# A change to a kernel

A Trainium2 kernel in raw Bass. Each change is traced through the code before it is run; then its result is given, and at the end why.

## The inputs

From the reference program:

~~~python
D_MODEL = 1024
BATCH = 1
SEQ = 1024
DEPTH = 1
DEC_BATCH = 8
DEC_SEQ = 8
PAST_LEN = 2048
PAGE_SIZE = 128
N_HEADS = 8
HEAD_DIM = 64
N_KV_HEADS = 2
GROUP = N_HEADS // N_KV_HEADS
ATTN_WIDTH = N_HEADS * HEAD_DIM
KV_WIDTH = N_KV_HEADS * HEAD_DIM
WINDOW = 128
BLOCK = WINDOW
POOL_WIDTH = D_MODEL // 2
POOL_WINDOWS = (2, 4, 8, 16)
N_POOL_GROUPS = len(POOL_WINDOWS)
POOL_GROUP_WIDTH = POOL_WIDTH // N_POOL_GROUPS
POOL_STATE = max(POOL_WINDOWS) - 1
D_FF = 4 * D_MODEL
N_BUCKETS = 32
MAX_DISTANCE = 128
RMS_EPS = 1e-6
NEG_INF = -1e30
IN_WIDTH = ATTN_WIDTH + 2 * KV_WIDTH + POOL_WIDTH + 2 * D_MODEL
SPLITS = (ATTN_WIDTH, ATTN_WIDTH + KV_WIDTH, ATTN_WIDTH + 2 * KV_WIDTH,
          ATTN_WIDTH + 2 * KV_WIDTH + POOL_WIDTH,
          ATTN_WIDTH + 2 * KV_WIDTH + POOL_WIDTH + D_MODEL)
kernel_name = "hybrid_swa_sink_pool_gated_decode_step"
_drawn_inputs = setup_inputs
def setup_inputs(seed: int = 0) -> dict:
    key = jax.random.key(seed)
    ks = jax.random.split(key, 24)
    nrm = lambda k, shape, s: jax.random.normal(k, shape, jnp.float32) * s
    n_pages = PAST_LEN // PAGE_SIZE
    del n_pages
    return {
        "x_prompt": nrm(ks[0], (BATCH, SEQ, D_MODEL), 1.0),
        "x_sample": nrm(ks[1], (DEC_BATCH, DEC_SEQ, D_MODEL), 1.0),
        "cache_k_win": nrm(ks[2], (DEPTH, DEC_BATCH, WINDOW, N_KV_HEADS, HEAD_DIM), 1.0),
        "cache_v_win": nrm(ks[3], (DEPTH, DEC_BATCH, WINDOW, N_KV_HEADS, HEAD_DIM), 1.0),
        "state_pool": nrm(ks[4], (DEPTH, DEC_BATCH, POOL_STATE, POOL_WIDTH), 1.0),
        "norm_pre_mix": 1.0 + nrm(ks[5], (DEPTH, D_MODEL), 0.05),
        "norm_post_mix": 1.0 + nrm(ks[6], (DEPTH, D_MODEL), 0.05),
        "norm_pre_mlp": 1.0 + nrm(ks[7], (DEPTH, D_MODEL), 0.05),
        "norm_post_mlp": 1.0 + nrm(ks[8], (DEPTH, D_MODEL), 0.05),
        "w_in": nrm(ks[9], (DEPTH, D_MODEL, IN_WIDTH), D_MODEL ** -0.5),
        "b_in": nrm(ks[10], (DEPTH, IN_WIDTH), 0.02),
        "attn_sinks": nrm(ks[11], (DEPTH, N_HEADS), 0.5),
        "rel_bias_table": nrm(ks[12], (N_BUCKETS, N_HEADS), 0.5),
        "w_attn_up": nrm(ks[13], (DEPTH, ATTN_WIDTH, D_MODEL), ATTN_WIDTH ** -0.5),
        "w_pool_grp": nrm(ks[14], (DEPTH, N_POOL_GROUPS, POOL_GROUP_WIDTH, POOL_GROUP_WIDTH), POOL_GROUP_WIDTH ** -0.5),
        "pool_scale": 1.0 + nrm(ks[15], (DEPTH, POOL_WIDTH), 0.1),
        "w_pool_up": nrm(ks[16], (DEPTH, POOL_WIDTH, D_MODEL), POOL_WIDTH ** -0.5),
        "w_out": nrm(ks[17], (DEPTH, D_MODEL, D_MODEL), D_MODEL ** -0.5),
        "w_mlp_up": nrm(ks[18], (DEPTH, D_MODEL, D_FF), D_MODEL ** -0.5),
        "w_mlp_down": nrm(ks[19], (DEPTH, D_FF, D_MODEL), D_FF ** -0.5),
    }
def setup_inputs(seed=0):
    import zlib
    import numpy as np
    out = dict(_drawn_inputs(seed))
    spreads = {}
    factors = {'b_in': 2.69, 'attn_sinks': 8.0}
    for name, (base, spread) in spreads.items():
        noise = np.random.default_rng([zlib.crc32(name.encode()), seed]).standard_normal(out[name].shape)
        drawn = base * np.exp(spread * noise) if base else spread * noise
        out[name] = __import__('jax').numpy.asarray(drawn.astype(out[name].dtype))
    for name, factor in factors.items():
        out[name] = (out[name] * factor).astype(out[name].dtype)
    return out
~~~

## The kernel

This version passes the check below. Parts that the changes do not touch are left out, as marked.

~~~python
import math
from contextlib import ExitStack
import numpy as np
import concourse.bass as bass
from concourse import mybir
D = 1024
SEQ = 1024
NB_DEC, T_DEC = 8, 8
SROWS = NB_DEC * T_DEC
ROWS = SEQ + SROWS
P = 128
KD = D // P
HEADS, HD, KVH = 8, 64, 2
GRP = HEADS // KVH
KVW = KVH * HD
AW = HEADS * HD
WIN = 128
# ... lines 18 to 28 left out
NBLK = SEQ // P
RT = NBLK + 1
KXW = WIN + T_DEC
# ... lines 32 to 34 left out
SCALE = HD ** -0.5
U_K, U_V, U_Q, U_UP = 0, 1, 2, 6
# ... lines 37 to 47 left out
G_M = G_E + RT
UPS, DOWNS = NC_ * FB, RT
ORDER = [0, 1, 2, RT - 1, 3, 4, 5, 6, 7]
# ... lines 51 to 59 left out
    (5, 0), (5, 1), (6, 0), (3, 0), (6, 1), (3, 1), (7, 0), (7, 1), (5, 2), (5, 3), (6, 2), (3, 2), (6, 3), (3, 3),
    (7, 2), (7, 3), "sample"])}
W_COPIED = {m: i for i, m in enumerate([
    (1, 0), (1, 1), (2, 0), (2, 1), (1, 2), (4, 0), (4, 1), (1, 3), (2, 2), (2, 3), (4, 2), (4, 3)])}
N_DONE, N_ADD, N_COPY, N_TMP = len(W_DONE), len(W_ADDED), len(W_COPIED), 4
W_A21, W_A11, W_A22, W_A12, W_S1, W_S2, W_S3, W_S4 = range(8)
W_B12, W_B11, W_B21, W_B22, W_T1, W_T2, W_T3, W_T4 = range(8)
W_TERMS = {1: (W_A11, W_B11), 2: (W_A12, W_B21), 3: (W_S4, W_B22), 4: (W_A22, W_T4), 5: (W_S1, W_T1), 6: (W_S2, W_T2),
           7: (W_S3, W_T3)}
W_LO = {0: 0, 1: 1, 2: 2, "sample": 3, 3: 4}
NVEC = 62
O_GAIN = NVEC * P
# ... lines 72 to 78 stand in the diff
    return [(0, 0), (1, 0), (0, 1), (2, 0), (1, 1), (2, 1)] if j == 0 else [(c, x) for c in range(NC_) for x in range(2)]
# ... lines 80 to 87 stand in the diff
        return "A"
    if g < G_D + 12:
        return "D"
    return "A" if (g - G_D) % 12 < 6 else "D"
FREED = []
_n = {"A": 0, "D": 0}
for _g in range(G_E):
    _e = group_reader(_g)
    _n[_e] += 1
    FREED.append((_e, _n[_e]))
A0, D0 = _n["A"], _n["D"]
def unit_end(n):
    if n < U_D:
        return g_in(n, 2) + 1
    j, x = divmod(n - U_D, 3)
    return g_gate(j, x, 2) + 1 if x < 2 else g_mix(j, 2, 1) + 1
A_UNITS = 4 * GRP + 1
A_STEPS = A_UNITS + 2
FILL = NC_ * (U_D - U_Q - 1)
assert FILL == A_STEPS + 2
def filler(i):
    return U_Q + 1 + i // NC_, i % NC_
def build(nc, I, O):
# ... lines 111 to 113 left out
    with ctx:
        T = ROWS * 4
        def at(name, shape, off, dt=f32):
            return nc.alloc_sbuf_tensor_at(name, shape, dt, offset=16512 + off)
        XN, R16, R24, R32 = 0, 16 * T, 24 * T, 32 * T
        A1 = R16 + 19584
        A2 = R32 + 18432
        A3 = 40 * T
        CON = A3 + 8704
        RING = CON + 5472
        xn = at("xn", [P, 2, KD, ROWS], XN, f32r)
        xrow = at("xrow", [P, NBLK, D], R24)
        xrow_s = at("xrow_s", [SROWS, D], A2 + 5120)
        xsq = at("xsq", [P, D], A2)
        rs = at("rs", [P, RT], A2 + 4608)
        ss = at("ss", [P, RT], RING - 64)
# ... lines 130 to 137 stand in the diff
        wgrp = at("wgrp", [P, PT_, P], A1 + 10240)
        bias_s = at("bias_s", [P, KVH, KXW + 1], A1 + 12288)
        stat = at("stat", [P, 7, 4, 4], A1 + 13408)
        tails = at("tails", [P, PT_, PSTATE + SROWS], A1 + 13856)
        qo = at("qo", [P, 2, GRP, ROWS], R24, f32r)
        kk = at("kk", [P, 2, ROWS], R32, f32r)
        vT = at("vT", [P, ROWS], R32 + 2 * T)
        vnew = at("vnew", [T_DEC, NB_DEC, KVW], R32 + 2 * T)
        vr = at("vr", [P, NBLK, KVW], R32 + 3 * T)
        kf = at("kf", [P, WIN + SROWS], R32 + 3 * T + 4096)
        vlast = at("vlast", [P, KVW], R32 + 3 * T + 4096)
# ... lines 149 to 155 left out
        kxT = at("kxT", [P, NB_DEC, KXW], A3)
        qs = at("qs", [P, NB_DEC, GRP, T_DEC], A3 + 4352)
        src_s = at("src_s", [32, KVH, KXW + 1], A3 + 5376)
        perm_s = at("perm_s", [32, P], A3 + 6496)
# ... lines 160 to 165 left out
        mix = at("mix", [P, KD, ROWS], R16)
        wo = at("wo", [P, KD, 2, D], R24, f32r)
        xr = at("xr", [P, 2, D], R16)
        h = at("h", [P, 3, D], R16 + 8192)
        n2 = at("n2", [P, 2, D], R16 + 20480)
        g1 = at("g1", [P, D], R16 + 28672)
        rstat = at("rstat", [P, 4, RT], R16 + 34304)
        fold = at("fold", [P, SROWS], R16 + 34464)
# ... lines 174 to 181 left out
        acc = at("acc", [P, NBLK, D], R16)
        acc_s = at("acc_s", [P, D], CON + 1312)
        fa = [at("fa0", [P, 384], R16 + 32768), at("fa1", [P, 384], R32 + 32768)]
# ... lines 185 to 193 left out
        hb = at("hb", [P, RT, D], XN)
        fg = at("fg", [P, 2, D], XN + 36864)
        ysq = at("ysq", [P, D], XN + 45056)
        ident = at("ident", [P, P], CON)
        earlier = at("earlier", [P, P], CON + 512)
        vec = at("vec", [P, 64], CON + 1024)
        sink = at("sink", [P, HEADS], CON + 1280)
# ... lines 201 to 204 left out
        ps = ctx.enter_context(nc.psum_tensor("ps", [P, 8, 512], f32))
        h_dram = nc.dram_tensor("residual_rows", [RT, P, D], f32).ap()
        bias_dram = nc.dram_tensor("bias_by_distance", [HEADS, 2, FY], f32).ap()
        def packed(offset, *dims):
            steps = [math.prod(dims[i + 1:]) for i in range(len(dims))]
            return bass.AP(tensor=I["vectors"].tensor, offset=offset, ap=[[st, n] for st, n in zip(steps, dims)])
# ... lines 211 to 215 left out
        x_in = [sem(f"x_in{i}") for i in range(RT)]
        gbc_in, vec_in, tab_in, kc_in, st_in = (sem(n) for n in ("gbc_in", "vec_in", "tab_in", "kc_in", "st_in"))
        late_in, src_in, rev_in, brow_out = (sem(n) for n in ("late_in", "src_in", "rev_in", "brow_out"))
        eps_set, ident_set, zeroed, consts = (sem(n) for n in ("eps_set", "ident_set", "zeroed", "consts"))
        x_ss, x_sd, x_rs, x_n, x_t, x_hi, x_lo = (sem("x_" + n) for n in ("ss", "sd", "rs", "n", "t", "hi", "lo"))
        brow_p, brow_r, g_p = (sem(n) for n in ("brow_p", "brow_r", "gain_p"))
        sb_p, pads = (sem(n) for n in ("sb_p", "pads"))
        v_diff, p_one = sem("v_diff"), sem("p_one")
        v_t, v_r, vn_r, ko_r, kf_r, in_hi = (sem(n) for n in ("v_t", "v_r", "vn_r", "ko_r", "kf_r", "in_hi"))
# ... lines 225 to 236 left out
        hb_in = [sem(f"hb_in{i}") for i in range(RT)]
# ... lines 238 to 240 left out
        wd_in, wd_sum, wd_hi, wd_lo = (sem("wd_" + n) for n in ("in", "sum", "hi", "lo"))
# ... lines 242 to 246 left out
        def bank_of(g):
            return g % 2 if g < G_GATE0 else g % 4
        def before_in_bank(g):
            q = g - 1
            while q >= 0 and bank_of(q) != bank_of(g):
                q -= 1
            return q
        def slot(n):
            if U_E < n < U_M:
                s, i = wo, n - U_E
            elif n >= U_M:
# ... lines 258 to 265 stand in the diff
            if n > U_E:
                return G_E
            return unit_end(n - 2) if n >= 2 else 0
        def up_done(i):
            return G_M + i + 1
        def down_done(p):
            return G_M + UPS + p + 1
        def up_at(j, c):
            return NC_ * j + c
        def lanes(r):
            return slice(0, P if r < NBLK else SROWS)
# ... lines 277 to 286 left out
        def vcol(n):
            return {U_K: GRP, U_V: GRP + 1}.get(n, n - U_Q if n < U_UP else n)
# ... lines 289 to 298 left out
        def keys(u, x):
            if u == A_UNITS - 1:
                return 0, KXW
# ... lines 302 to 307 left out
                return qo[:, part, u // 4, c0:c0 + 2 * P], ps[:, 6, 0:2 * P]
            dst = qo[:, part, :, SEQ:ROWS].rearrange("p i (b t) -> p i b t", t=T_DEC)
            src = ps[:, 6, 0:2 * P].rearrange("p (b i t) -> p i b t", b=NB_DEC, i=GRP)
            return dst, src
        @block.sync
        def _(sp):
            def unit(n, s):
                sp.dma_start(raw[:, s, :], I["weights"][n]).then_inc(raw_in[s], 16)
            def x_load(r):
                if r < NBLK:
                    sp.dma_start(xrow[:, r, :], I["x_prompt"][0, r * P:(r + 1) * P, :]).then_inc(x_in[r], 16)
# ... lines 319 to 325 stand in the diff
            sp.dma_start(table[:, :], I["rel_bias_table"]).then_inc(tab_in, 16)
            sp.dma_start(onehot[:, :, :], I["bucket_onehot"]).then_inc(tab_in, 16)
            x_load(3)
            unit(U_V, 1)
            sp.dma_start(vec[:, 0:62], packed(0, P, NVEC)).then_inc(vec_in, 16)
            for r in range(4, RT):
                x_load(r)
            with sp.Fori(1, (U_W + 2) // 2) as pair:
                for s in range(2):
                    sp.wait_ge(w_lo, pair * 2 + (s - 1))
                    unit(pair * 2 + s, s)
            def wino_loads(w):
                for s in range(2):
                    sp.dma_start(wdf[:, 2 * s:2 * s + 2, :].rearrange("p a n -> p (a n)"),
                                 I["weights"][w * 2 + (U_DN + s)]).then_inc(wd_in, 16)
                for s in range(2):
                    sp.wait_ge(w_lo, w * 2 + (U_W + 2 + s - 1))
                    unit(w * 2 + (U_W + 2 + s), s)
            sp.wait_ge(es_p, 1)
            wino_loads(0)
            with sp.Fori(1, N_WINO) as w:
                sp.wait_ge(w_done, w * N_DONE)
                wino_loads(w)
            for n in range(U_L + 2, U_DN):
                sp.wait_ge(w_lo, n - 1)
                unit(n, n % 2)
            for i, p in enumerate(Y_SEQ[:-1]):
                r = ORDER[p]
                sp.wait_ge(y_r, i + 1)
                if r < NBLK:
                    sp.dma_start(O["y_prompt"][0, r * P:(r + 1) * P, :], hb[:, r, :]).then_inc(y_out, 16)
                else:
                    sp.dma_start(O["y_sample"].rearrange("b t n -> (b t) n"), hb[0:SROWS, r, :]).then_inc(y_out, 16)
            r = ORDER[-1]
            sp.wait_ge(y_early, 1)
            sp.dma_start(O["y_prompt"][0, r * P:(r + 1) * P, 0:512], hb[:, r, 0:512]).then_inc(y_out, 16)
            sp.wait_ge(y_out, 16 * (RT + 1))
        @block.gpsimd
        def _(pool):
            pool.memset(eps, EPS).then_inc(eps_set, 1)
            pool.memset(ident[:, :], 0.0).then_inc(zeroed, 1)
            pool.wait_ge(zeroed, 1)
            pool.affine_select(out=ident[:, :], in_=ident[:, :], compare_op=ALU.not_equal, fill=1.0,
                               base=0, pattern=[[-1, P]], channel_multiplier=1).then_inc(ident_set, 1)
            pool.memset(one_row[:, :], 1.0).then_inc(consts, 1)
# ... lines 371 to 375 left out
            pool.dma_start(sink[:, :], I["attn_sinks"].to_broadcast([P, HEADS])).then_inc(src_in, 16)
            pool.dma_start(perm_s[:, :], I["query_perm"]).then_inc(src_in, 16)
            pool.dma_start(src_s[:, :, KXW:KXW + 1], I["sink_rows"].unsqueeze(2), allow_slow_non_contiguous=True)\
                .then_inc(src_in, 16)
# ... lines 380 to 382 left out
            for r in range(RT):
# ... lines 384 to 386 left out
            for i in range(GRP):
                pool.dma_start(src_s[T_DEC * i:T_DEC * (i + 1), :, 0:KXW], bass.AP(
                    tensor=bias_dram.tensor, offset=2 * FY * i + WIN - T_DEC,
                    ap=[[1, T_DEC], [2 * FY * GRP, KVH], [1, KXW]])).then_inc(src_in, 16)
            pool.dma_start(ups[:, :, :, 0:PSTATE], packed(O_STATE, P, PT_, NB_DEC, PSTATE)).then_inc(st_in, 16)
            pool.dma_start(kxT[:, :, 0:WIN], packed(O_K, P, NB_DEC, WIN)).then_inc(kc_in, 16)
            pool.dma_start(vcache[:, :, :], I["cache_v_win"][0].rearrange("b s g d -> s b (g d)")).then_inc(late_in, 16)
            pool.dma_start(wgrp[:, :, :], I["w_pool_grp"][0].rearrange("t c d -> c t d")).then_inc(late_in, 16)
            pool.dma_start(inv_cnt[:, :, :].rearrange("p t n -> p (t n)"),
                           I["inv_count"].to_broadcast([P, PT_ * 16])).then_inc(late_in, 16)
            for src, dst in (("cache_k_win", "k_win_sample"), ("cache_v_win", "v_win_sample")):
                pool.dma_start(O[dst][0, :, 0:WIN - T_DEC].rearrange("b s g d -> b (s g d)"),
# ... lines 399 to 406 stand in the diff
            pool.wait_ge(ko_r, 3)
            pool.dma_start(O["v_win_prompt"][0, 0].rearrange("s g d -> s (g d)"), vlast[:, :]).then_inc(rows_out, 16)
            pool.wait_ge(vn_r, 1)
            pool.dma_start(O["v_win_sample"][0, :, WIN - T_DEC:WIN].rearrange("b t g d -> t b (g d)"),
                           vnew[:, :, :]).then_inc(rows_out, 16)
            steps = [0]
            def chained(ins):
                steps[0] += 1
                ins.then_inc(pl, 1)
                pool.wait_ge(pl, steps[0])
            def window(src, scratch, w, width, at_col):
                span, cur, n, i = 1, src, width + w - 1, 0
                base = at_col - (w - 1)
                while span < w:
                    n -= span
                    chained(pool.tensor_tensor(scratch[i % 2](0, n), cur(base + span, n), cur(base, n), ALU.add))
# ... lines 423 to 431 left out
            for t in range(PT_):
                w = 2 ** (t + 1)
                for c, (c0, width) in enumerate(CH):
                    width = min(width, SEQ - c0)
                    pool.wait_ge(freed["A"], FREED[g_in(U_UP + t, c)][1])
                    s = window(lambda a, n: upp[:, t, a:a + n], row, w, width, PSTATE + c0)
                    first = 16 if c0 == 0 else 0
                    if first:
                        chained(pool.tensor_tensor(s(0, first), s(0, first), inv_cnt[:, t, :], ALU.mult))
                    chained(pool.tensor_scalar(s(first, width - first), s(first, width - first), 1.0 / w, None, ALU.mult))
                    chained(pool.tensor_tensor(upp[:, t, c0:c0 + width], s(0, width),
                                               upp[:, t, PSTATE + c0:PSTATE + c0 + width], ALU.subtract))
                chained(pool.tensor_copy(tails[:, t, 0:PSTATE], upp[:, t, SEQ:SEQ + PSTATE]))
                chained(pool.tensor_copy(tails[:, t, PSTATE:].rearrange("p (b s) -> p b s", s=T_DEC),
                                         ups[:, t, :, PSTATE:]))
                s = window(lambda a, n: ups[:, t, :, a:a + n], per_seq, w, T_DEC, PSTATE)
                chained(pool.tensor_scalar(s(0, T_DEC), s(0, T_DEC), 1.0 / w, None, ALU.mult))
                x = ups[:, t, :, PSTATE:]
                chained(pool.tensor_tensor(x, s(0, T_DEC), x, ALU.subtract))
# ... lines 451 to 457 left out
            def x_row(r):
                src = I["x_prompt"][0, r * P:(r + 1) * P, :] if r < NBLK else I["x_sample"].rearrange("b t n -> (b t) n")
# ... lines 460 to 466 left out
            for r in range(RT):
                pool.wait_ge(h_r, r + 1)
                pool.dma_start(h_dram[r, lanes(r), :], h[lanes(r), r % 3, :]).then_inc(h_out[r % 3], 16)
                if r + 2 < RT:
# ... lines 471 to 524 left out
        def _(act):
            def split(n):
                act.wait_ge(raw_in[n % 2], 16 * (n // 2 + 1))
                if slot_free(n):
                    act.wait_ge(done, slot_free(n))
                act.activation(slot(n)[0], raw[:, n % 2, :], ACT.Copy).then_inc(w_hi, 1)
            def x_stats(r):
                n = P if r < NBLK else SROWS
                src = xrow[:, r, :] if r < NBLK else xrow_s[:, :]
                act.wait_ge(x_in[r], 16)
                act.wait_ge(x_sd, r + 1)
                act.activation(xsq[0:n, :], src, ACT.Square, accum_out=ss[0:n, r:r + 1]).then_inc(x_ss, 1)
                act.wait_ge(x_ss, r + 1)
                act.activation(rs[0:n, r:r + 1], ss[0:n, r:r + 1], ACT.Sqrt, bias=eps[0:n], scale=1.0 / D).then_inc(x_sd, 1)
            def x_high(r):
                n = P if r < NBLK else SROWS
                act.wait_ge(x_t, r + 1)
                src = ps[:, 2 + 2 * (r % 2):4 + 2 * (r % 2), :].rearrange("p a (k n) -> p (a k) n", n=P)
                act.activation(xn[:, 0, :, r * P:r * P + n], src[:, :, 0:n], ACT.Copy).then_inc(x_hi, 1)
            def in_group(n, c):
                g = g_in(n, c)
                c0, w = CH[c]
                b = vec[:, vcol(n):vcol(n) + 1]
                act.wait_ge(done, g + 1)
                src = ps[:, bank_of(g), 0:w]
                if n == U_V:
                    m = min(w, SEQ - c0)
                    one = act.activation(vT[:, c0:c0 + m].rearrange("p (b n) -> p b n", n=P)[:, :, ::-1],
                                         src[:, 0:m].rearrange("p (b n) -> p b n", n=P), ACT.Identity, bias=b)
                    if w > m:
                        act.activation(vT[:, SEQ:], src[:, m:w], ACT.Identity, bias=b)
                        one = act.activation(vf[:, :], src[:, m - WIN:m], ACT.Identity, bias=b)
                    one.then_inc(freed["A"], 1)
                elif n >= U_UP:
                    t = n - U_UP
                    np_ = min(w, SEQ - c0)
                    one = act.activation(upp[:, t, PSTATE + c0:PSTATE + c0 + np_], src[:, 0:np_], ACT.Identity, bias=b)
                    if w > np_:
                        one = act.activation(ups[:, t, :, PSTATE:],
                                             src[:, np_:w].rearrange("p (b s) -> p b s", s=T_DEC), ACT.Identity, bias=b)
                    one.then_inc(freed["A"], 1)
# ... lines 566 to 571 stand in the diff
            x_stats(0)
            x_stats(1)
            x_stats(2)
            x_high(0)
            split(U_K)
            x_high(1)
            x_high(2)
# ... lines 579 to 612 stand in the diff
                u = s
                if u < A_UNITS:
                    act.wait_ge(stats, u + 1)
                    act.activation(stat[:, ES, u % 4, :], stat[:, DD, u % 4, :], ACT.Exp, scale=SCALE)
                    for x in range(4):
                        k0, kw = keys(u, x)
                        p_ = pr[:, u % 2, x, k0:k0 + kw]
                        one = act.activation(p_, p_, ACT.Exp, bias=stat[:, NM, u % 4, x:x + 1], scale=SCALE,
                                             accum_out=stat[:, LL, u % 4, x:x + 1])
                    one.then_inc(expd, 1)
                n, c = filler(s + 1)
                if n == U_UP and c == 0:
                    act.wait_ge(pads, 1)
                in_group(n, c)
                if c == 0:
                    split(n + 1)
# ... lines 629 to 640 left out
            in_group(*filler(FILL - 1))
            def gate(j, x, c):
# ... lines 643 to 648 left out
                if c == 0:
                    split(U_D + 3 * j + x + 1)
# ... lines 651 to 663 left out
            for j in range(KD):
# ... lines 665 to 668 left out
                if j + 1 < KD:
                    act.wait_ge(done, g_mix(j, 0, 1) + 1)
                    split(U_D + 3 * j + 3)
            for c in range(NC_):
                act.wait_ge(mixed, 3 * (KD - 1))
                act.activation(xn[:, 0, 0:KD - 1, cs(c)], mix[:, 0:KD - 1, cs(c)], ACT.Copy).then_inc(m_hi, 1)
                if c == 0:
                    split(U_E)
                if c == 1:
                    split(U_E + 1)
# ... lines 679 to 715 left out
            for e in range(2, KD):
                split(U_E + e)
            split(U_M)
# ... lines 719 to 745 left out
            act.activation(two(s_both[:, :]), ps[:, pair(RT - 1), :], ACT.Copy).then_inc(es_c, 1)
# ... lines 747 to 806 left out
            split(U_M + 1)
# ... lines 808 to 850 left out
            r, n = ORDER[-1], RT - 1
# ... lines 852 to 855 left out
            act.wait_ge(freed["D"], D0 + RT)
# ... lines 857 to 860 left out
            act.wait_ge(y_r, RT)
            act.dma_start(O["y_prompt"][0, r * P:(r + 1) * P, 512:], hb[:, r, 512:]).then_inc(y_out, 16)
        @block.vector
        def _(dve):
            def lo(n):
                dve.wait_ge(w_hi, n + 1)
                hi_, lo_ = slot(n)
                dve.tensor_tensor(lo_, raw[:, n % 2, :], hi_.bitcast(f32), ALU.subtract).then_inc(w_lo, 1)
            steps = [0]
            def chained(ins):
                steps[0] += 1
                ins.then_inc(dvs, 1)
                dve.wait_ge(dvs, steps[0])
            def x_scale(r):
                n = P if r < NBLK else SROWS
                x = xrow[:, r, :] if r < NBLK else xrow_s[:, :]
                dve.wait_ge(x_sd, r + 2)
                dve.reciprocal(rs[0:n, r:r + 1], rs[0:n, r:r + 1]).then_inc(x_rs, 1)
                dve.wait_ge(x_rs, r + 1)
                dve.scalar_tensor_tensor(out=two(x), in0=two(x), scalar=rs[0:n, r:r + 1], in1=ps[0:n, 6:8, :],
                                         op0=ALU.mult, op1=ALU.mult).then_inc(x_n, 1)
            def x_low(r):
                n = P if r < NBLK else SROWS
                dve.wait_ge(x_hi, r + 1)
                src = ps[:, 2 + 2 * (r % 2):4 + 2 * (r % 2), :].rearrange("p a (k n) -> p (a k) n", n=P)
                dve.tensor_tensor(xn[:, 1, :, r * P:r * P + n], src[:, :, 0:n],
                                  xn[:, 0, :, r * P:r * P + n].bitcast(f32), ALU.subtract).then_inc(x_lo, 1)
            his = [0]
            def in_group(n, c):
                g = g_in(n, c)
                w = CH[c][1]
                b = vec[:, vcol(n):vcol(n) + 1]
                if n == U_V or n >= U_UP:
                    return
                his[0] += 1
                if his[0] == 1:
                    dve.wait_ge(vec_in, 16)
                dve.wait_ge(in_hi, his[0])
                src = ps[:, bank_of(g), 0:w]
                dst = kk if n == U_K else qo[:, :, n - U_Q, :]
                if c == NC_ - 1:
                    new = src[:, w - SROWS:w]
                    if n == U_K:
                        dve.tensor_scalar(kf[:, :], src[:, w - SROWS - WIN:w], b, None, ALU.add).then_inc(kf_r, 1)
                        dve.tensor_scalar(kxT[:, :, WIN:], new.rearrange("p (b s) -> p b s", s=T_DEC), b, None, ALU.add)
                    else:
                        dve.tensor_scalar(qs[:, :, n - U_Q, :], new.rearrange("p (b s) -> p b s", s=T_DEC), b, None, ALU.add)
                dve.scalar_tensor_tensor(out=dst[:, 1, cs(c)], in0=src, scalar=b, in1=dst[:, 0, cs(c)].bitcast(f32),
                                         op0=ALU.add, op1=ALU.subtract).then_inc(freed["D"], 1)
            dve.wait_ge(g_p, 1)
            x_scale(0)
            x_scale(1)
            x_scale(2)
            x_low(0)
            lo(U_K)
            x_low(1)
            x_low(2)
            dve.wait_ge(brow_p, 1)
            dve.wait_ge(consts, 2)
            dve.tensor_scalar(brow[:, 0, WIN:2 * WIN], ps[0:HEADS, 1, 0:P], 1.0 / SCALE, None, ALU.mult)
            dve.tensor_scalar(brow[:, 1, WIN - 1:2 * WIN - 1], ps[0:HEADS, 1, P:2 * P], 1.0 / SCALE, None, ALU.mult)\
                .then_inc(brow_r, 1)
# ... lines 923 to 955 stand in the diff
                u = s
                if u < A_UNITS:
                    if u == 0:
                        dve.wait_ge(rev_in, 16)
                    dve.wait_ge(qk, u + 1)
                    if u >= 2:
                        dve.wait_ge(pt_t, u - 1)
                    for x in range(4):
                        k0, kw = keys(u, x)
                        bi = bias_s[:, x // 2, 0:KXW] if u == A_UNITS - 1 else bias[:, GRP * (x // 2) + u // 4, k0:k0 + kw]
                        one = dve.tensor_tensor_reduce(out=pr[:, u % 2, x, k0:k0 + kw], in0=scores(x)[:, k0:k0 + kw],
# ... lines 967 to 970 left out
                    if u < A_UNITS - 1:
                        sk = sink[:, :].rearrange("p (g i) -> p g i", g=KVH)[:, :, u // 4:u // 4 + 1].to_broadcast([P, KVH, 2])
                    else:
                        sk = bias_s[:, :, KXW:].to_broadcast([P, KVH, 2])
                    v4 = lambda row: stat[:, row, u % 4, :].rearrange("p (g b) -> p g b", g=KVH)
                    chained(dve.tensor_tensor(v4(MM), v4(MX), sk, ALU.max))
                    dve.tensor_tensor(v4(DD), sk, v4(MM), ALU.subtract)
                    dve.tensor_scalar(stat[:, NM, u % 4, :], stat[:, MM, u % 4, :], -SCALE, None, ALU.mult).then_inc(stats, 1)
                u = s - 1
                if 0 <= u < A_UNITS:
                    dve.wait_ge(expd, u + 1)
                    chained(dve.tensor_tensor(stat[:, RR, u % 4, :], stat[:, LL, u % 4, :], stat[:, ES, u % 4, :], ALU.add))
                    chained(dve.reciprocal(stat[:, RR, u % 4, :], stat[:, RR, u % 4, :]))
# ... lines 984 to 988 left out
                    for x in range(4):
                        k0, kw = keys(u, x) if u == A_UNITS - 1 else (0, WIN)
                        p_ = pr[:, u % 2, x, k0:k0 + kw]
                        one = dve.tensor_scalar(p_, p_, stat[:, RR, u % 4, x:x + 1], None, ALU.mult)
                    one.then_inc(p_norm, 1)
                n, c = filler(s + 1)
                in_group(n, c)
                if c == 0:
                    lo(n + 1)
# ... lines 998 to 1003 left out
                if 0 <= u < A_UNITS:
# ... lines 1005 to 1009 left out
                    else:
                        dve.wait_ge(consts, 3)
                        dve.wait_ge(pt_a, u + 1)
                        dve.tensor_tensor(pt[:, 4:8, :], pt[:, 0:4, :], earlier[:, :].unsqueeze(1).to_broadcast([P, 4, P]),
                                          ALU.mult).then_inc(pt_d, 1)
            in_group(*filler(FILL - 1))
            lo(U_D + 1)
            lo(U_D + 2)
            for t in range(PT_):
                for c in range(NC_):
                    g = G_GRP + NC_ * t + c
                    dve.wait_ge(z_hi, NC_ * t + c + 1)
                    dve.scalar_tensor_tensor(out=zz[:, 1, t, cs(c)], in0=ps[:, bank_of(g), 0:CH[c][1]],
                                             scalar=vec[:, V_PS + t:V_PS + t + 1], in1=zz[:, 0, t, cs(c)].bitcast(f32),
                                             op0=ALU.mult, op1=ALU.subtract).then_inc(freed["D"], 1)
            def mix_part(j, c, x):
# ... lines 1026 to 1029 left out
                dve.tensor_tensor(gate, ps[:, bank_of(g), 0:w], gate, ALU.mult).then_inc(freed["D"], 1)
# ... lines 1031 to 1038 left out
            for j in range(KD):
                n = U_D + 3 * j
                if j:
                    lo(n + 1)
                    lo(n + 2)
                for c, x in mix_order(j):
                    mix_part(j, c, x)
                    if (c, x) == (0, 1) and j + 1 < KD:
                        lo(n + 3)
                    if (c, x) == (0, 1) and j == KD - 1:
                        mix_low(0, 0)
                        lo(U_E)
                        mix_low(0, 1)
            lo(U_E + 1)
            for e in range(2, KD):
                lo(U_E + e)
# ... lines 1055 to 1057 left out
            lo(U_M)
            dve.tensor_tensor(fold[:, :], ident[:, 0:SROWS], ident[:, SROWS:P], ALU.add).then_inc(folds, 1)
            def gained(r):
# ... lines 1061 to 1066 left out
                dve.tensor_tensor(two(h[q, r % 3, :]), ps[q, pair(r), :], two(g1[q, :]), ALU.mult)
# ... lines 1068 to 1071 left out
                dve.scalar_tensor_tensor(out=h[q, r % 3, :], in0=h[q, r % 3, :], scalar=rstat[q, 1, r:r + 1],
                                         in1=xr[q, r % 2, :], op0=ALU.mult, op1=ALU.add).then_inc(h_r, 1)
            def normed(r):
# ... lines 1075 to 1082 left out
                dve.scalar_tensor_tensor(out=n2[q, r % 2, :], in0=h[q, r % 3, :], scalar=rstat[q, 3, r:r + 1],
                                         in1=g2[q, :], op0=ALU.mult, op1=ALU.mult).then_inc(n_r, 1)
# ... lines 1085 to 1108 left out
                dve.tensor_tensor(a, a, src, ALU.add).then_inc(freed["D"], 1)
# ... lines 1110 to 1203 left out
            lo(U_M + 1)
# ... lines 1205 to 1231 left out
            def scaled(p):
# ... lines 1233 to 1235 left out
                if r < NBLK:
                    dve.wait_ge(freed["D"], D0 + p + 1)
                    dve.tensor_tensor(fg[:, i % 2, :], acc[:, r, :], g3[:, :], ALU.mult).then_inc(y_g, 1)
                else:
                    dve.wait_ge(y_sq, i + 1)
                    dve.tensor_tensor(two(fg[q, i % 2, :]), ps[q, 0:2, :], two(g3[q, :]), ALU.mult).then_inc(y_g, 1)
            def finish(p):
# ... lines 1243 to 1250 left out
                dve.scalar_tensor_tensor(out=hb[q, r, :], in0=fg[q, i % 2, :], scalar=rstat[q, 1, r:r + 1],
                                         in1=hb[q, r, :], op0=ALU.mult, op1=ALU.add).then_inc(y_r, 1)
# ... lines 1253 to 1261 left out
            r, n = ORDER[-1], RT - 1
            for half, (ready, freeing) in enumerate(((y_half, y_part), (done, freed["D"]))):
# ... lines 1264 to 1268 left out
                dve.tensor_tensor(fg[:, n % 2, cols], a, g3[:, cols], ALU.mult).then_inc(y_g, 1)
# ... lines 1270 to 1274 left out
            for half, ready in enumerate((y_early, y_r)):
                cols = slice(half * 512, half * 512 + 512)
                dve.scalar_tensor_tensor(out=hb[:, r, cols], in0=fg[:, n % 2, cols], scalar=rstat[:, 1, r:r + 1],
                                         in1=hb[:, r, cols], op0=ALU.mult, op1=ALU.add).then_inc(ready, 1)
        @block.tensor
        def _(pe):
            def need(n):
                pe.wait_ge(w_lo, n + 1)
# ... lines 1283 to 1301 left out
            def full_group(g, n, c):
                bank_free(g)
                products(ps[:, bank_of(g), 0:CH[c][1]], [(wtile(n, k), rows(xn, k, c)) for k in range(KD)], True)
            def turn(out, src, n=P):
                return pe.transpose(out, src, ident[0:n, 0:n])
            def backwards(t, first, n):
                return t[:, first:first + n][:, ::-1]
            def x_turn(r):
                n = P if r < NBLK else SROWS
                pe.wait_ge(x_n, r + 1)
                if r >= 2:
                    pe.wait_ge(x_lo, r - 1)
                for k in range(KD):
                    src = xrow[:, r, k * P:(k + 1) * P] if r < NBLK else xrow_s[:, k * P:(k + 1) * P]
                    mm = turn(ps[:, 2 + 2 * (r % 2) + k // 4, (k % 4) * P:(k % 4) * P + n], src, n)
# ... lines 1317 to 1331 stand in the diff
                full_group(g_in(n, c), n, c)
            pe.wait_ge(x_hi, NC_)
            pe.wait_ge(w_hi, U_K + 1)
            out = ps[:, bank_of(g_in(U_K, 0)), 0:CH[0][1]]
            for k in range(KD):
                pe.matmul(out, wtile(U_K, k)[0], rows(xn, k, 0)[0], start=(k == 0), stop=False)
            need(U_K)
            for k in range(KD):
                pe.matmul(out, wtile(U_K, k)[1], rows(xn, k, 0)[0], start=False, stop=False)
            pe.wait_ge(x_lo, NC_)
            for k in range(KD):
# ... lines 1343 to 1363 stand in the diff
            for b in range(NB_DEC):
                turn(ps[0:T_DEC, 6 + b // 4, (b % 4) * P:(b % 4 + 1) * P], vT[:, SEQ + b * T_DEC:SEQ + (b + 1) * T_DEC])
# ... lines 1366 to 1381 stand in the diff
                    if u % 4 == 0:
                        pe.wait_ge(freed["D"], FREED[g_in(U_Q + u // 4, 2)][1])
                    for x in (0, 2, 1, 3):
                        g, b, (k0, kw) = x // 2, 2 * (u % 4) + x % 2, keys(u, x)
                        lane = slice(g * HD, (g + 1) * HD)
                        first = (b + 1) * P - kw
                        q_ = [qo[lane, part, u // 4, b * P:(b + 1) * P] for part in range(2)]
                        k_ = [backwards(kk[lane, part, :], first, kw) for part in range(2)]
                        out = scores(x)[:, k0:k0 + kw]
                        pe.matmul(out, q_[0], k_[0], start=True, stop=False)
                        pe.matmul(out, q_[0], k_[1], start=False, stop=False)
                        mm = pe.matmul(out, q_[1], k_[0], start=False, stop=True)
                else:
                    pe.wait_ge(kc_in, 16)
                    for b in range(NB_DEC):
                        for g in range(KVH):
                            lane, part = slice(g * HD, (g + 1) * HD), slice(32 * (b % 4), 32 * (b % 4) + 32)
                            mm = pe.matmul(scores(2 * g + b // 4)[part, 0:KXW], qs[lane, b, :, :].rearrange("p i t -> p (i t)"),
                                           kxT[lane, b, :], start=True, stop=True)
                mm.then_inc(qk, 1)
            def turn_probs(u):
# ... lines 1403 to 1406 left out
                else:
                    pe.wait_ge(ko_r, 3)
# ... lines 1409 to 1420 left out
            def weigh_values(u):
# ... lines 1422 to 1427 left out
                if u < A_UNITS - 1:
                    for i in range(2):
                        b = 2 * (u % 4) + i
                        for g in range(KVH):
                            mm = pe.matmul(ps[g * HD:(g + 1) * HD, 6, i * P:(i + 1) * P],
                                           vr[:, b, g * HD:(g + 1) * HD], pt[:, 2 * g + i, :], start=True, stop=(b == 0))
                        for g in range(KVH):
# ... lines 1435 to 1437 left out
                else:
                    pe.wait_ge(late_in, 16 * 3)
                    for b in range(NB_DEC):
                        part, cols = slice(32 * (b % 4), 32 * (b % 4) + 32), slice(32 * b, 32 * b + 32)
                        for g in range(KVH):
                            pe.matmul(ps[g * HD:(g + 1) * HD, 6, cols], vcache[:, b, g * HD:(g + 1) * HD],
                                      pt[:, 2 * (2 * g + b // 4), part], start=True, stop=False)
                        for g in range(KVH):
# ... lines 1446 to 1448 left out
            def filler_group(i):
                n, c = filler(i)
                need(n)
                full_group(g_in(n, c), n, c)
# ... lines 1453 to 1462 left out
            def gate_groups(j):
                for x in range(2):
                    need(U_D + 3 * j + x)
                    for c in range(NC_):
                        full_group(g_gate(j, x, c), U_D + 3 * j + x, c)
# ... lines 1468 to 1487 left out
            for j in range(KD):
# ... lines 1489 to 1491 left out
                need(n + 2)
# ... lines 1493 to 1543 left out
            def down_tile(p):
# ... lines 1545 to 1549 left out
                if r == RT - 1:
# ... lines 1551 to 1565 left out
            for k in range(KD):
                need(U_E + k)
# ... lines 1568 to 1667 left out
            sample_sum(ps[:, pair(RT - 1), :], s_both, done)
# ... lines 1669 to 1673 left out
            pe.wait_ge(n2_lo, RT)
# ... lines 1675 to 1720 left out
def vector_rows(x):
    b = x["b_in"][0]
    q = b[:AW].reshape(KVH, GRP, HD).transpose(1, 0, 2).reshape(-1)
    parts = [q, b[AW:], x["norm_pre_mix"][0], x["norm_post_mix"][0], x["norm_pre_mlp"][0], x["norm_post_mlp"][0],
# ... lines 1725 to 1730 left out
def sink_rows(x):
    return np.repeat(x["attn_sinks"][0].reshape(KVH, GRP).T, T_DEC, axis=0)
def weight_units(x):
# ... lines 1734 to 1737 left out
    q = by_tile(w[:, :AW].reshape(D, KVH, GRP, HD).transpose(0, 2, 1, 3).reshape(D, AW))
    k, v, up = by_tile(w[:, COL_K:COL_V]), by_tile(w[:, COL_V:COL_UP]), by_tile(w[:, COL_UP:COL_GA])
    ga, gp = by_tile(w[:, COL_GA:COL_GP]), by_tile(w[:, COL_GP:])
    au = x["w_attn_up"][0].reshape(KVH, GRP, HD, D).transpose(1, 0, 2, 3).reshape(AW, D)
# ... lines 1742 to 1750 left out
_INS = ["x_prompt", "x_sample", "cache_k_win", "cache_v_win", "state_pool", "norm_pre_mix", "attn_sinks",
        "rel_bias_table", "w_pool_grp"]
_OUTS = [("y_prompt", (1, SEQ, D)), ("y_sample", (NB_DEC, T_DEC, D)),
         ("k_win_prompt", (1, 1, WIN, KVH, HD)), ("v_win_prompt", (1, 1, WIN, KVH, HD)),
         ("pool_state_prompt", (1, 1, PSTATE, PW)),
         ("k_win_sample", (1, NB_DEC, WIN, KVH, HD)), ("v_win_sample", (1, NB_DEC, WIN, KVH, HD)),
         ("pool_state_sample", (1, NB_DEC, PSTATE, PW))]
def kernel(**inputs):
# ... lines 1759 to 1768 left out
    for name, a in given.items():
        arrays[f"in_{name}"] = a
        ins[name] = nc.dram_tensor(f"in_{name}", a.shape, _mybir.dt.from_np(a.dtype), kind="ExternalInput").ap()
# ... lines 1772 to 1775 left out
    return tuple(r.results[0][f"out_{name}"] for name, _ in _OUTS)
~~~

## The check

Each version is built for the chip and then run in the instruction-level simulator with its race detector on. The run must end, and the outputs must be finite and agree with the reference within bounds. A version can fail by a data race, a semaphore race, a deadlock, NaN or inf, wrong values, a read of memory that it has not written, or a refusal by the build. The simulator fills memory that was never written with NaN and refuses most reads of bytes that still belong to an earlier tile.

## Change 1, to the kernel above

~~~diff
--- before.py
+++ after.py
@@ -72,7 +72,7 @@
 O_K = O_GAIN + 3 * D
 O_STATE = O_K + P * NB_DEC * WIN
 def g_in(n, c):
-    return 2 * c + n if n < U_Q else 3 * n + c
+    return 3 * c + n if n <= U_Q else 3 * n + c
 def g_gate(j, x, c):
     return (G_GATE0 if j == 0 else G_D + 12 * j) + 3 * x + c
 def mix_order(j):
@@ -80,8 +80,8 @@
 def g_mix(j, c, x):
     return G_D + 12 * j + 6 + mix_order(j).index((c, x))
 def group_reader(g):
-    if g < 3 * U_Q:
-        return "DA"[g % 2]
+    if g < 3 * (U_Q + 1):
+        return "DAD"[g % 3]
     if g < G_GATE0:
         return "A" if g >= 3 * U_UP else "D"
     if g < G_GRP:
@@ -130,8 +130,9 @@
         brow = at("brow", [HEADS, 2, FY], R16)
         onehot = at("onehot", [BUCKETS, 2, P], R16 + 3072)
         table = at("table", [BUCKETS, HEADS], R16 + 4096)
-        g_row = at("g_row", [1, D], R16 + 10304)
-        one_row = at("one_row", [1, P], R16 + 14400)
+        g_row = at("g_row", [1, D], R16 + 12544)
+        one_row = at("one_row", [1, P], R16 + 16640)
+        wq = at("wq", [P, 1, 2, D], R16 + 4352, f32r)
         upp = at("upp", [P, PT_, PSTATE + SEQ], R16)
         ups = at("ups", [P, PT_, NB_DEC, PSTATE + T_DEC], R16 + 16640)
         bias = at("bias", [P, HEADS, 2 * WIN], A1)
@@ -258,8 +259,14 @@
                 s, i = wr, (n + 1) % 2
             else:
                 s, i = wr, n % 2
+            if n == U_Q:
+                s, i = wq, 0
             return s[:, i, 0, :], s[:, i, 1, :]
         def slot_free(n):
+            if n <= U_Q:
+                return 0
+            if n <= U_Q + 2:
+                return unit_end({U_Q + 1: U_V, U_Q + 2: U_K}[n])
             if n >= U_M + 1:
                 assert n < U_M + 2
                 return G_E + RT - 1
@@ -319,7 +326,6 @@
                 else:
                     sp.dma_start(xrow_s[:, :], I["x_sample"].rearrange("b t n -> (b t) n")).then_inc(x_in[r], 16)
             x_load(0)
-            sp.dma_start(g_row[:, :], I["norm_pre_mix"]).then_inc(gbc_in, 16)
             x_load(1)
             x_load(2)
             unit(U_K, 0)
@@ -399,8 +405,8 @@
                                I[src][0, :, T_DEC:WIN].rearrange("b s g d -> b (s g d)")).then_inc(moved_out, 16)
             pool.dma_start(O["pool_state_sample"][0, :, 0:PSTATE - T_DEC].rearrange("b s n -> b (s n)"),
                            I["state_pool"][0, :, T_DEC:PSTATE].rearrange("b s n -> b (s n)")).then_inc(moved_out, 16)
+            pool.wait_ge(ko_r, 2)
             pool.memset(upp[:, :, 0:PSTATE], 0.0).then_inc(pads, 1)
-            pool.wait_ge(ko_r, 2)
             pool.dma_start(O["k_win_prompt"][0, 0].rearrange("s g d -> s (g d)"), kout[:, 0, :]).then_inc(rows_out, 16)
             pool.dma_start(O["k_win_sample"][0, :, WIN - T_DEC:WIN].rearrange("b t g d -> b t (g d)"),
                            kout[0:SROWS, 1, :]).then_inc(rows_out, 16)
@@ -566,6 +572,7 @@
                 else:
                     dst = kk[:, 0, cs(c)] if n == U_K else qo[:, 0, n - U_Q, cs(c)]
                     act.activation(dst, src, ACT.Identity, bias=b).then_inc(in_hi, 1)
+            act.dma_start(g_row[:, :], I["norm_pre_mix"]).then_inc(gbc_in, 16)
             act.wait_ge(eps_set, 1)
             act.activation(rs[:, 0:1], eps, ACT.Sqrt).then_inc(x_sd, 1)
             act.wait_ge(x_sd, 1)
@@ -579,34 +586,34 @@
             x_stats(3)
             split(U_V)
             x_stats(4)
-            x_stats(5)
-            x_high(3)
-            x_stats(6)
-            x_high(4)
             act.wait_ge(vec_in, 16)
             in_group(U_K, 0)
+            x_high(3)
+            x_stats(5)
+            split(U_Q)
+            in_group(U_V, 0)
+            x_high(4)
             x_high(5)
+            x_stats(6)
+            in_group(U_Q, 0)
             x_stats(7)
-            in_group(U_V, 0)
+            x_stats(8)
+            in_group(U_K, 1)
             x_high(6)
-            x_stats(8)
             x_high(7)
-            in_group(U_K, 1)
+            in_group(U_V, 1)
             x_high(8)
-            in_group(U_V, 1)
+            in_group(U_Q, 1)
             in_group(U_K, 2)
-            split(U_Q)
             in_group(U_V, 2)
-            in_group(U_Q, 0)
             split(U_Q + 1)
+            in_group(U_Q, 2)
             act.wait_ge(v_t, 1)
             act.activation(vnew[:, :, :], ps[0:T_DEC, 6:8, :].rearrange("p a (b n) -> p (a b) n", n=P), ACT.Copy)\
                 .then_inc(vn_r, 1)
             act.activation(kout[:, 0, :], ps[:, 4, 0:P], ACT.Copy).then_inc(ko_r, 1)
             act.activation(kout[0:SROWS, 1, :], ps[0:SROWS, 4, P:2 * P], ACT.Copy).then_inc(ko_r, 1)
             act.activation(vlast[:, :], ps[:, 4, 2 * P:3 * P], ACT.Copy).then_inc(ko_r, 1)
-            in_group(U_Q, 1)
-            in_group(U_Q, 2)
             in_group(*filler(0))
             split(U_Q + 2)
             for s in range(A_STEPS):
@@ -923,33 +930,33 @@
             x_scale(3)
             lo(U_V)
             x_scale(4)
+            in_group(U_K, 0)
+            x_low(3)
             x_scale(5)
-            x_low(3)
+            lo(U_Q)
+            x_low(4)
+            x_low(5)
             x_scale(6)
-            x_low(4)
-            in_group(U_K, 0)
-            x_low(5)
+            in_group(U_Q, 0)
             x_scale(7)
+            x_scale(8)
+            in_group(U_K, 1)
             x_low(6)
-            x_scale(8)
             x_low(7)
-            in_group(U_K, 1)
             x_low(8)
+            in_group(U_Q, 1)
             in_group(U_K, 2)
-            lo(U_Q)
-            in_group(U_Q, 0)
             lo(U_Q + 1)
+            in_group(U_Q, 2)
+            dve.wait_ge(sb_p, 1)
+            chained(dve.tensor_copy(bias_s[:, :, :], ps[:, 5, 0:KVH * (KXW + 1)].rearrange("p (g n) -> p g n", g=KVH)))
+            dve.tensor_scalar(bias_s[:, :, KXW:], bias_s[:, :, KXW:], 1.0 / SCALE, None, ALU.mult)
+            chained(dve.tensor_scalar(sink[:, :], sink[:, :], 1.0 / SCALE, None, ALU.mult))
             dve.wait_ge(v_t, 1)
             dve.tensor_copy(vr[:, :, :], ps[:, 2:4, :].rearrange("p a (b n) -> p (a b) n", n=P)).then_inc(v_r, 1)
             dve.wait_ge(v_r, 1)
             for b in range(1, NBLK):
                 dve.tensor_tensor(vd[b][:, :], vr[:, b - 1, :], vr[:, b, :], ALU.subtract).then_inc(v_diff, 1)
-            in_group(U_Q, 1)
-            dve.wait_ge(sb_p, 1)
-            chained(dve.tensor_copy(bias_s[:, :, :], ps[:, 3, 0:KVH * (KXW + 1)].rearrange("p (g n) -> p g n", g=KVH)))
-            dve.tensor_scalar(bias_s[:, :, KXW:], bias_s[:, :, KXW:], 1.0 / SCALE, None, ALU.mult)
-            chained(dve.tensor_scalar(sink[:, :], sink[:, :], 1.0 / SCALE, None, ALU.mult))
-            in_group(U_Q, 2)
             in_group(*filler(0))
             lo(U_Q + 2)
             for s in range(A_STEPS):
@@ -1317,15 +1324,22 @@
                 mm.then_inc(x_t, 1)
             pe.wait_ge(ident_set, 1)
             pe.wait_ge(consts, 1)
+            def keep_warm(n):
+                for _ in range(n):
+                    pe.matmul(ps[:, 0, 0:P], ident[:, :], ident[:, :], start=True, stop=True)
+            keep_warm(5)
             pe.wait_ge(gbc_in, 16)
             for half in range(2):
                 mm = pe.matmul(ps[:, 6 + half, :], one_row[:, :], g_row[:, half * 512:(half + 1) * 512], start=True, stop=True)
             mm.then_inc(g_p, 1)
+            keep_warm(5)
             x_turn(0)
             x_turn(1)
             pe.wait_ge(tab_in, 16 * 2)
             pe.matmul(ps[0:HEADS, 1, 0:2 * P], table[:, :], onehot[:, :, :], start=True, stop=True).then_inc(brow_p, 1)
+            keep_warm(3)
             x_turn(2)
+            keep_warm(6)
             def kv_group(n, c):
                 need(n)
                 pe.wait_ge(x_lo, min(3 * c + 3, RT))
@@ -1343,21 +1357,24 @@
                 mm = pe.matmul(out, wtile(U_K, k)[0], rows(xn, k, 0)[1], start=False, stop=(k == KD - 1))
             mm.then_inc(done, 1)
             x_turn(3)
-            x_turn(4)
             pe.wait_ge(brow_r, 1)
             kv_group(U_V, 0)
+            x_turn(4)
             x_turn(5)
+            kv_group(U_Q, 0)
+            kv_group(U_K, 1)
             x_turn(6)
-            kv_group(U_K, 1)
             x_turn(7)
+            kv_group(U_V, 1)
             x_turn(8)
-            kv_group(U_V, 1)
+            kv_group(U_Q, 1)
             kv_group(U_K, 2)
             kv_group(U_V, 2)
-            need(U_Q)
-            full_group(g_in(U_Q, 0), U_Q, 0)
+            kv_group(U_Q, 2)
+            pe.wait_ge(x_lo, RT)
+            pe.wait_ge(src_in, 16 * 7)
+            pe.matmul(ps[:, 5, 0:KVH * (KXW + 1)], perm_s[:, :], src_s[:, :, :], start=True, stop=True).then_inc(sb_p, 1)
             pe.wait_ge(freed["A"], FREED[g_in(U_V, 2)][1])
-            pe.wait_ge(x_lo, RT)
             pe.wait_ge(kf_r, 1)
             for b in range(NBLK):
                 turn(ps[:, 2 + b // 4, (b % 4) * P:(b % 4 + 1) * P], vT[:, b * P:(b + 1) * P])
@@ -1366,16 +1383,12 @@
             turn(ps[:, 4, 0:P], kf[:, 0:WIN])
             turn(ps[:, 4, 2 * P:3 * P], vf[:, :])
             turn(ps[0:SROWS, 4, P:2 * P], kf[:, WIN:]).then_inc(v_t, 1)
-            full_group(g_in(U_Q, 1), U_Q, 1)
-            pe.wait_ge(v_r, 1)
-            pe.wait_ge(vn_r, 1)
-            pe.wait_ge(ko_r, 3)
-            pe.wait_ge(src_in, 16 * 7)
-            pe.matmul(ps[:, 3, 0:KVH * (KXW + 1)], perm_s[:, :], src_s[:, :, :], start=True, stop=True).then_inc(sb_p, 1)
-            full_group(g_in(U_Q, 2), U_Q, 2)
             def score_products(u):
                 if u == 0:
                     pe.wait_ge(dvs, 2)
+                    pe.wait_ge(v_r, 1)
+                    pe.wait_ge(vn_r, 1)
+                    pe.wait_ge(ko_r, 3)
                 if u:
                     pe.wait_ge(s_free, u)
                 if u < A_UNITS - 1:
~~~

### Trace

1. Hunks in order.
 - `g_in` becomes `3 * c + n` for K, V and the first Q unit.
 - `group_reader` becomes `"DAD"[g % 3]` for g < 9.
 - `g_row` and `one_row` move, and `wq` is new at R16+4352.
 - `slot` sends U_Q to `wq`; `slot_free` gets special cases for units 0 to 4.
 - The `g_row` load moves from the sync queue to the ACT queue.
 - The Pool memset of `upp` moves behind `ko_r` 2.
 - The ACT and DVE preludes are reordered, and `bias_s` is read from bank 5.
 - PE gains `keep_warm` in bank 0, a new group order and the `sb_p` matmul in bank 5. The `v_r`, `vn_r` and `ko_r` waits move into `score_products(0)`.

2. Group numbers. K, V, Q for c=0 are 0, 1, 2; for c=1 they are 3, 4, 5; for c=2 they are 6, 7, 8. Unit 3 starts at 9, so there is no gap. PE issues K0, V0, Q0, K1, V1, Q1, K2, V2, Q2, which is the order of `done`. ACT consumes them in the same order. Readers are D, A, D repeated, giving D six and A three, the old totals, so A0 and D0 hold. DVE handles K0, Q0, K1, Q1, K2, Q2, and ACT raises `in_hi` in that same order, so `his[0]` matches.

3. Banks 0 and 1. g=2 follows g=0 (D count 1), g=3 follows g=1 (A 1), g=4 follows g=2 (D 2), g=5 follows g=3 (D 3), g=6 follows g=4 (A 2), g=7 follows g=5 (D 4), g=8 follows g=6 (D 5). `before_in_bank` finds each predecessor from the numbering. The body of `bank_free` is left out. `keep_warm` writes bank 0 only. Its last call precedes K0, which starts there with `start=True`, and nobody reads bank 0 before that. The bias row product is in bank 1, and V0 still waits for `brow_r`. Nothing collides.

4. Does the interleaving deadlock?
 - ACT K0 needs `done` 1 and `vec_in` 16. `x_high(3)` needs `x_turn(3)`, hence `x_n` 4 and `x_lo` 2, both earlier on DVE.
 - ACT `split(U_Q)` needs `raw_in[0]` 32. Sync loads unit 2 after `w_lo` 1.
 - V0 needs `w_lo` 2. `x_turn(4)` needs `x_n` 5 and `x_lo` 3. `x_turn(5)` needs `x_n` 6 and `x_lo` 4, which `x_scale(5)` and `x_low(3)` give before DVE waits in `lo(U_Q)` on `w_hi` 3.
 - Q0 needs `w_lo` 3. DVE `x_scale(6)` needs `x_sd` 8 from `x_stats(6)`, which ACT reaches before Q0.
 - `x_scale(7)` and `x_scale(8)` need 9 and 10. ACT gives both after Q0 and before K1.
 - K1 waits `x_lo` 6, given by `x_low(5)`. `x_turn(6)`, `x_turn(7)` and `x_turn(8)` need `x_lo` 5, 6, 7, each already on DVE.
 - Last: K2 needs `x_lo` 9. DVE gives it before Q1. DVE `lo(U_Q + 1)` needs `w_hi` 4, which ACT raises after V2; V2 needs only D 4. Q2 needs D 5, raised by DVE K2 before that `lo`. The chain runs.

5. Weight slots. U_K is wr 0, U_V is wr 1, U_Q is `wq`. Unit 3 reuses wr 1, and `slot_free(3)` is `unit_end(U_V)` = 8, so V2 (g=7) is complete. Unit 4 reuses wr 0 with threshold 7, so K2 is complete. Unit 5 waits `unit_end(3)` = 12. `wtile` is in omitted lines; `slot` is the printed mapping.

6. Bytes of `wq`: 2 x 1024 x 4 = 8192, so R16+4352 to 12544. `brow` ends at 3072 if FY is 384, `onehot` at 4096, `table` at 4128. `g_row` covers 12544 to 16640 and `one_row` 16640 to 17152. They are disjoint. Placements in omitted lines cannot be checked.

7. Can `upp` writes damage `wq`? The pad of t=2 is at 8312 and of t=3 at 12468, both inside it. The memset now follows `pool.wait_ge(ko_r, 2)`. ACT raises `ko_r` after `v_t`, whose PE turn stands behind Q2. The Trainium skill's TensorE page states that MATMULs start and complete in program order, so `wq` has been read. The waits of ACT for `pads` come later than its own `ko_r` increments, so no cycle forms. The bodies of `upp` are written by ACT after Q2.

8. Does the Pool DMA into `ups` (R16+16640) overwrite `one_row` too early? It is issued after the `src_s` gathers, which read `bias_dram`. That data comes from `brow`, which DVE completes after `brow_p`, and PE issues `brow_p` after both gain matmuls. The wait itself sits in omitted Pool lines, but the gathers cannot be right without it. On that dependence the overlap is ordered.

9. `qo` shares R24 with `xrow`. Q0 high writes bytes 0 to 1536 (row block 0). Q0 low writes 17408 to 18944, inside block 4 (16384 to 20480). DVE does this after `x_low(5)`, so `x_t` reached 6 and block 4 has been turned. Q1 low ends at 20480. Q2 low covers 20480 to 21760 in block 5, also turned; Q2 high touches blocks 0 and 1. None touches blocks 6 or 7.

10. Bank 5 and the late waits. `sb_p` follows `x_lo` 9, so ACT and DVE have finished reading banks 2 to 5. `src_in` has seven increments: sink, perm, sink rows, four gathers, matching 16*7. The turns that follow use banks 2, 3, 4, 6 and 7, never 5, while DVE copies bank 5. Banks 6 and 7 held the gains; `x_lo` 9 also implies `x_scale(8)` has finished. Before the turns `freed["A"]` 3 and `kf_r` still stand. DVE's two `chained` calls still make `dvs` 2 after both the bank 5 copy and the sink scaling. `v_r`, `vn_r` and `ko_r` 3 are waited for before the first scores. PE work between the turns and that point is partly omitted; the printed filler group 9 uses bank 1.

11. Moved `g_row` load: ACT issues it first, and PE waits `gbc_in` 16 as before. `keep_warm` reads `ident` after `ident_set`, with legal fp32 operands and 128 columns.

12. Weighing. Riskiest is `wq` lying under the `upp` pads, closed by the memset behind `pool.wait_ge(ko_r, 2)`. Next is Q0 low over `xrow` block 4, closed by `x_low(5)` standing first on DVE. No printed line leaves an opening. Residual doubt is omitted placements under R16+4352 and the omitted Pool loop. The forecast is a pass.

Verdict before the run: it passes the check (chance of passing: 86 in 100).

### Result

The version passed the check.

## Why change 1 passed

A near version read memory that it had not written, or went out of bounds:

~~~text
RuntimeError: Attempt to read data for sbuf tensor wq_60 (id: 17) accessed memory that's potentially conflicting with
  - upp_61 (line 117, 
~~~

From that version to this one:

~~~diff
--- before.py
+++ after.py
@@ -406,6 +406,6 @@
             pool.dma_start(O["pool_state_sample"][0, :, 0:PSTATE - T_DEC].rearrange("b s n -> b (s n)"),
                            I["state_pool"][0, :, T_DEC:PSTATE].rearrange("b s n -> b (s n)")).then_inc(moved_out, 16)
+            pool.wait_ge(ko_r, 2)
             pool.memset(upp[:, :, 0:PSTATE], 0.0).then_inc(pads, 1)
-            pool.wait_ge(ko_r, 2)
             pool.dma_start(O["k_win_prompt"][0, 0].rearrange("s g d -> s (g d)"), kout[:, 0, :]).then_inc(rows_out, 16)
             pool.dma_start(O["k_win_sample"][0, :, WIN - T_DEC:WIN].rearrange("b t g d -> b t (g d)"),
@@ -1387,4 +1387,7 @@
                 if u == 0:
                     pe.wait_ge(dvs, 2)
+                    pe.wait_ge(v_r, 1)
+                    pe.wait_ge(vn_r, 1)
+                    pe.wait_ge(ko_r, 3)
                 if u:
                     pe.wait_ge(s_free, u)
~~~

The riskiest overlap is `wq`, bytes 4352 to 12544 past `R16`, beneath `upp`, whose rows are 1039 × 4 = 4156 bytes. The 60-byte pads of t=2 (from 8312) and t=3 (from 12468) fall inside `wq`. The Pool memset of these pads is held by `pool.wait_ge(ko_r, 2)`. ACT raises `ko_r` after `v_t`. PE raises `v_t` behind Q2, the last reader of `wq`, and the TensorE page has MATMULs complete in program order.

The near version issued the memset before that wait. Its message names a read of `wq` conflicting with `upp`. The reading instruction is not named; likely the DVE split or a Q matmul. The rule is the checker's, from the message: most reads are refused once some of their bytes belong to another tensor. Physically, zeros could replace weights (not run).

The kernel before the change had the same early memset but no `wq`. Its `g_row`, beneath the t=3 pad, was read by the gain matmuls before `brow_p`, on which the earlier gathers depend.

The second hunk adds the waits on `v_r`, `vn_r` and `ko_r` 3. `dvs` 2 now precedes the `vr` copy, so it no longer covers those evacuations. A version lacking only these waits was not run.

On a chip. No chip run of this version is shown, and a pass in the simulator leaves that open.

The trace in hindsight. The forecast was right. Step 7 decided it: pads at 8312 and 12468 inside `wq`, and the memset behind `ko_r` 2. Step 10 also found the moved evacuation waits.

Step 4 is false in "V2 needs only D 4": `kv_group` also waits `need(U_V)`, which is `w_lo` 2, and `x_lo` 9. Both are met by then, so the chain still runs.

Steps 3, 5, 6, 8 and 10 lean on left-out lines: the body of `bank_free`, `wtile`, FY and the neighbours under R16, the Pool wait before the gathers, and part of the PE work. The pass settles, for the simulator, that none of these opened a fault.

To carry over. When a new weight buffer is laid under a later tensor, compute the bytes of every small early write to that tensor, pads included, and check that each waits for a signal raised after the weight's last read.
